# A change to a kernel

A Trainium2 kernel in Tile for eight cores. Each change is traced through the code before it is run; then its result is given, and at the end why.

## The inputs

From the reference program:

~~~python
D_MODEL = 1024
BATCH = 1
SEQ = 512
DEPTH = 1
D_MIX = D_MODEL
N_DN_HEADS = 4
DN_HEAD_DIM = 128
D_DN = N_DN_HEADS * DN_HEAD_DIM
CONV_K = 4
CHUNK = 64
POOL_WINDOWS = (2, 4, 8, 16)
N_POOL_GROUPS = len(POOL_WINDOWS)
D_POOL = D_MIX - D_DN
POOL_GROUP_DIM = D_POOL // N_POOL_GROUPS
D_IN_PROJ = 4 * D_DN + 2 * N_DN_HEADS + D_POOL
SPLITS = (3 * D_DN, 4 * D_DN, 4 * D_DN + N_DN_HEADS, 4 * D_DN + 2 * N_DN_HEADS)
N_EXPERTS = 32
TOP_K = 4
D_EXPERT = D_MODEL
SWIGLU_LIMIT = 7.0
SWIGLU_ALPHA = 1.702
MOE_BLOCK = 256
RMS_EPS = 1e-6
L2_EPS = 1e-6
kernel_name = 'hybrid_deltanet_pool_moe_block'
_drawn_inputs = setup_float32
def setup_float32(seed: int = 0) -> dict:
    key = jax.random.key(0)
    ks = jax.random.split(key, 18)
    L = DEPTH
    f32 = jnp.float32
    def nrm(k, shape, scale):
        return jax.random.normal(k, shape, f32) * scale
    x = nrm(ks[0], (BATCH, SEQ, D_MODEL), 1.0)
    attn_norm_w = 1.0 + nrm(ks[1], (L, D_MODEL), 0.02)
    w_in = nrm(ks[2], (L, D_MODEL, D_IN_PROJ), D_MODEL ** -0.5)
    conv_w = nrm(ks[3], (L, CONV_K, 3 * D_DN), CONV_K ** -0.5)
    a_log = jnp.log(jax.random.uniform(ks[4], (L, N_DN_HEADS), f32, 1.0, 16.0))
    dt = jnp.exp(jax.random.uniform(ks[5], (L, N_DN_HEADS), f32, math.log(1e-3), math.log(1e-1)))
    dt_bias = dt + jnp.log(-jnp.expm1(-dt))
    dn_norm_w = 1.0 + nrm(ks[6], (L, DN_HEAD_DIM), 0.02)
    pool_w = nrm(ks[7], (L, N_POOL_GROUPS, POOL_GROUP_DIM, POOL_GROUP_DIM), POOL_GROUP_DIM ** -0.5)
    pool_scale = 1.0 + nrm(ks[8], (L, D_POOL), 0.1)
    w_out = nrm(ks[9], (L, D_MIX, D_MODEL), D_MIX ** -0.5)
    ffn_norm_w = 1.0 + nrm(ks[10], (L, D_MODEL), 0.02)
    w_router = nrm(ks[11], (L, D_MODEL, N_EXPERTS), D_MODEL ** -0.5)
    b_router = nrm(ks[12], (L, N_EXPERTS), 0.01)
    w_gate_up = nrm(ks[13], (L, N_EXPERTS, D_MODEL, 2 * D_EXPERT), D_MODEL ** -0.5)
    b_gate_up = nrm(ks[14], (L, N_EXPERTS, 2 * D_EXPERT), 0.01)
    w_down = nrm(ks[15], (L, N_EXPERTS, D_EXPERT, D_MODEL), D_EXPERT ** -0.5)
    b_down = nrm(ks[16], (L, N_EXPERTS, D_MODEL), 0.01)
    final_norm_w = 1.0 + nrm(ks[17], (D_MODEL,), 0.02)
    return {'x': x, 'attn_norm_w': attn_norm_w, 'w_in': w_in, 'conv_w': conv_w,
            'a_log': a_log, 'dt_bias': dt_bias, 'dn_norm_w': dn_norm_w,
            'pool_w': pool_w, 'pool_scale': pool_scale, 'w_out': w_out,
            'ffn_norm_w': ffn_norm_w, 'w_router': w_router, 'b_router': b_router,
            'w_gate_up': w_gate_up, 'b_gate_up': b_gate_up, 'w_down': w_down,
            'b_down': b_down, 'final_norm_w': final_norm_w}
def setup_float32(seed=0):
    import zlib
    import numpy as np
    out = dict(_drawn_inputs(seed))
    spreads = {}
    factors = {'b_gate_up': 8.0, 'b_down': 8.0, 'final_norm_w': 2.871}
    for name, (base, spread) in spreads.items():
        noise = np.random.default_rng([zlib.crc32(name.encode()), seed]).standard_normal(out[name].shape)
        drawn = base * np.exp(spread * noise) if base else spread * noise
        out[name] = __import__('jax').numpy.asarray(drawn.astype(out[name].dtype))
    for name, factor in factors.items():
        out[name] = (out[name] * factor).astype(out[name].dtype)
    return out
def setup_inputs():
    return {k: jnp.asarray(v).astype(jnp.bfloat16) for k, v in setup_float32(0).items()}
~~~

## The kernel

This version passes the check below. Parts that the changes do not touch are left out, as marked.

~~~python
import numpy as np
import concourse.bass as bass
from concourse import mybir
F32 = mybir.dt.float32
F16 = mybir.dt.float16
BF = mybir.dt.bfloat16
AF = mybir.ActivationFunctionType
ALU = mybir.AluOpType
ALL = ("core_a", "core_b", "hbm")
CAP = 96
NEG = -1.0e30
BIG = 60000.0
def input_shard_spec():
    return {
        "pool_w": (None, ("core_a", "core_b"), None, "hbm"),
        "pool_scale": (None, ALL),
        "dn_norm_w": (None, "hbm"),
# ... lines 18 to 20 left out
        "b_gate_up": (None, ALL, None),
        "w_down": (None, ALL, None, None),
    }
def _consts():
# ... lines 25 to 28 left out
    m8 = strict & blk(8)
    m32 = strict & blk(32) & ~blk(8)
    m128 = strict & ~blk(32)
    parts = [
        np.eye(128), p <= f, p < f,
        -1.0 * m8, -1.0 * m32, -1.0 * m128,
# ... lines 35 to 44 left out
def _select():
    return np.diag([1 / 2, 1 / 4, 1 / 8, 1 / 16]).astype(np.float32)
def dbg(name, ap):
    pass
def kernel(tc, ins, outs):
    nc = tc.nc
    G8 = [list(range(8))]
    x, w_in = ins["x"], ins["w_in"]
    cst = nc.inline_tensor(_consts(), name="cst_tab")
    NCST = 10 * 128 + 4 * 64 + 64
    selt = nc.inline_tensor(_select(), name="sel_tab")
    from contextlib import ExitStack
    es = ExitStack()
    with es:
        es.enter_context(tc.manual_schedule())
        sb = es.enter_context(tc.sbuf_pool(name="sb", bufs=1))
        ps = es.enter_context(tc.psum_pool(name="ps", bufs=8))
# ... lines 62 to 69 left out
        REST = 160 * K
# ... lines 71 to 86 left out
        LIM = 207 * K
        keep = Alloc((REST, LIM))
        a1 = Alloc((128 * K, 160 * K))
        def psum(shape, dt=F32, name="pt"):
            return ps.tile(shape, dt, name=name, tag="ps")
        cs = keep([128, NCST], F16, "cs")
        ident, tri_le, tri_lt, m8, m32, m128, bigM, bigQ, iota1, ones16 = (cs[:, i * 128:(i + 1) * 128] for i in range(10))
        bsum = cs[:, 1280:1536].rearrange("p (f j) -> p f j", f=4)
        corr = cs[:, 1536:1600].rearrange("p (w t) -> p w t", w=4)
        xt = a1([128, 4, 1024], BF, "xt")
        xn = a1([128, 4, 1024], F16, "xn")
        hT = a1([128, 8, 512], F16, "hT")
# ... lines 99 to 108 stand in the diff
        wrf = keep([128, 8, 32], F32, "wrf")
        br = keep([64, 32], BF, "br")
        poolw = keep([128, 64], BF, "poolw")
        selw = keep([128, 4], F32, "selw")
        x1 = keep([64, 1024], F32, "x1")
        st = keep([64, 8], F32, "st")
# ... lines 115 to 120 stand in the diff
        hsel = pid_v // 2
        def wcol(eng, pid, dst, base, n, half):
            off = base + (pid // 2) * 128
# ... lines 124 to 132 stand in the diff
        wcol(nc.sync, pid_s, win[:, :, 256:320], 1536, 64, True)
# ... lines 134 to 156 stand in the diff
            for q in range(8):
                for v in range(2):
                    nc.sync.dma_start(out=gu[e][:, q, v * 1024:(v + 1) * 1024],
                                      in_=guw[0, e, q * 128:(q + 1) * 128, v * 1024:(v + 1) * 1024])
        dn = [None] * 4
        def load_dn(e):
            dn[e] = at([128, 8, 1024], BF, f"dn{e}", OFF_DN[e % 2])
            for q in range(8):
                nc.sync.dma_start(out=dn[e][:, q, :], in_=dnw[0, e, q * 128:(q + 1) * 128, :])
        load_gu(0)
        wo = at([128, 8, 1024], BF, "wo", 144 * K)
        wout = ins["w_out"]
        xr = at([64, 1024], BF, "xr", 142 * K)
        def load_wo():
            for j in range(2):
                for q in range(4):
                    nc.sync.dma_start(out=wo[64 * j:64 * j + 64, 2 * q:2 * q + 2, :],
                                      in_=wout[0, 512 * j + 128 * q:512 * j + 128 * q + 128, :].rearrange("(r p) d -> p r d", p=64))
            nc.sync.dma_start(out=xr[:], in_=x[0, bass.ds(pid_s * 64, 64), :])
# ... lines 176 to 181 stand in the diff
        nc.vector.memset(cb[:, 2:3], float(-0.5 * np.log(128.0)))
# ... lines 183 to 188 stand in the diff
        nc.vector.tensor_copy(id32[:], cs[0:64, 0:64])
# ... lines 190 to 227 stand in the diff
                                 start=(k == 0), stop=(k == 7))
        def to_raw(n, pt):
            nc.vector.tensor_tensor(out=rawt[n][:, 3:515], in0=pt[:], in1=rxrow[:], op=ALU.mult)
        def conv(n, pc, taps=range(4)):
            ci = {"q": 0, "k": 4, "v": 8}[n]
# ... lines 233 to 243 stand in the diff
        def silu_act(n, pc):
            w = sg32[n]
            nc.scalar.activation(w[:], pc[:], AF.Exp, scale=-1.0)
            nc.scalar.activation(w[:], w[:], AF.Ln, bias=cb[:, 1:2])
            nc.scalar.activation(w[:], w[:], AF.Exp, scale=-1.0)
        def silu_mul(n, pc):
            nc.vector.tensor_tensor(out=s2[n][:], in0=sg32[n][:], in1=pc[:], op=ALU.mult)
        sq = {n: dnp([128, 512], BF, "sq" + n) for n in ("k", "q")}
        rt = {n: dnp([128, 512], F16, "rt" + n) for n in ("k", "q")}
        qkn = {n: dnp([128, 512], F16, "n" + n) for n in ("k", "q")}
        def l2_sq(n):
            nc.vector.tensor_tensor(out=sq[n][:], in0=s2[n][:], in1=s2[n][:], op=ALU.mult)
        def l2_sum(n, pq):
            nc.tensor.matmul(pq[:], lhsT=onesb[:], rhs=sq[n][:], start=True, stop=True)
        def l2_act(n, pq):
            nc.scalar.activation(sg32[n][:], pq[:], AF.Ln, bias=cb[:, 0:1])
            nc.scalar.activation(rt[n][:], sg32[n][:], AF.Exp, scale=-0.5, bias=cb[:, 2:3] if n == "q" else cb[:, 3:4])
        def l2_mul(n):
            nc.vector.tensor_tensor(out=qkn[n][:], in0=s2[n][:], in1=rt[n][:], op=ALU.mult)
        ik = psum([128, 512], F32, "ink")
        inproj("k", ik, range(6))
        pRx = psum([128, 512], F32, "pRx")
        for c in range(4):
            nc.tensor.matmul(C(pRx, c), lhsT=rxb[:, c, :], rhs=ident, start=True, stop=False)
# ... lines 268 to 294 stand in the diff
        nc.vector.scalar_tensor_tensor(out=sv(3), in0=sv(4), scalar=-1.0, in1=sv(4), op0=ALU.mult, op1=ALU.min)
        nc.scalar.activation(scf[:, 0:1], scf[:, 0:1], AF.Exp)
# ... lines 297 to 331 stand in the diff
        nc.vector.tensor_tensor(out=sv(7), in0=gtot, in1=gcum, op=ALU.subtract)
        nc.vector.tensor_scalar(out=sv(12), in0=gcum, scalar1=-1.0, scalar2=None, op0=ALU.mult)
        D = dnp([128, 4, 128], F16, "D")
# ... lines 335 to 374 stand in the diff
                nc.vector.tensor_copy(dst, src)
            else:
                nc.scalar.activation(dst, src, AF.Copy)
        def mm(i, pairs, name, n=128):
            pt = psum([128, 2, n], F32, name)
            for j in range(2):
                for a, (l, r) in enumerate(pairs):
                    nc.tensor.matmul(pt[:, j, :], lhsT=ident if l is None else l[:, j, :],
                                     rhs=ident if r is None else r[:, j, :], start=(a == 0), stop=(a == len(pairs) - 1))
            t = dnp([128, 2, n], F16, f"{name}{i}")
# ... lines 385 to 391 stand in the diff
        for i in range(2):
# ... lines 393 to 448 stand in the diff
            if i < 3:
                nc.gpsimd.memset(t[:, 0:16], 0.0)
            a = win_t[-1]
            nc.gpsimd.tensor_tensor(out=t[:, 16:528], in0=a[:, 16:528], in1=a[:, 16 - w:528 - w], op=ALU.add)
            win_t.append(t)
# ... lines 454 to 474 stand in the diff
        pU = psum([128, 4, 64], F32, "pU")
        first = True
        for i in range(2):
            pt = psum([128, 2, 128], F32, "pw")
            for j in range(2):
                c = 2 * i + j
                nc.tensor.matmul(pU[:, c, :], lhsT=NN[i][:, j, :], rhs=X3[i][:, j, 128:192], start=first, stop=False,
                                 skip_group_check=True)
                first = False
                nc.tensor.matmul(pU[:, c, :], lhsT=ident, rhs=X1[i][:, j, 128:192], start=False, stop=True,
                                 skip_group_check=True)
            for j in range(2):
                nc.tensor.matmul(pt[:, j, :], lhsT=X3[i][:, j, 0:128], rhs=NN[i][:, j, :], start=True, stop=False)
                nc.tensor.matmul(pt[:, j, :], lhsT=X1[i][:, j, 0:128], rhs=ident, start=False, stop=True)
# ... lines 489 to 507 stand in the diff
        ssb = dnp([64, 512], F32, "ssb")
        S = None
        def tail(c, vn, S):
            oc = slice(c * 128, (c + 1) * 128)
            if c > 0:
# ... lines 513 to 522 stand in the diff
            if c > 0:
                nc.tensor.matmul(pU[:, c, :], lhsT=wT[i][:, j, :], rhs=S[:], start=False, stop=True, skip_group_check=True)
            vn = dnp([128, 64], F16, f"vn{c}")
            nc.vector.tensor_copy(vn[:], pU[:, c, :])
            Sc = S
            if c < 3:
                pS = psum([128, 64], F32, "pS")
                nc.tensor.matmul(pS[:], lhsT=kd[:, c, :], rhs=vn[:], start=True, stop=True)
# ... lines 531 to 540 stand in the diff
        load_dn(1)
        tl = Alloc((64 * K, 96 * K))
        mr = tl([128, 8, 64], F16, "mr")
        sr = tl([64, 8, 64], F32, "sr")
        with tc.collective(replica_groups=G8, shared_outs=[mr[:], sr[:]], sems=1) as cc:
            n = cc.remote_dma_broadcast_einops(mr[:], mixT[:].rearrange("p (s f) -> p s f", s=8),
                                               remote_sem=cc.sems[0], rearrange="R P S F -> S P R F")
            n += cc.remote_dma_broadcast_einops(sr[:], ssb[:].rearrange("p (s f) -> p s f", s=8),
# ... lines 549 to 552 left out
        nc.vector.tensor_tensor(out=sh[:], in0=sr5[:, :, 0, :], in1=sr5[:, :, 1, :], op=ALU.add)
        nc.scalar.activation(sh[:], sh[:], AF.Ln, scale=1.0 / 128, bias=cb[0:64, 0:1])
        nc.scalar.activation(sh[:], sh[:], AF.Exp, scale=-0.5)
        mr5 = mr[0:64].rearrange("p (h s) f -> p h s f", s=2)
        nc.vector.tensor_tensor(out=mr5, in0=mr5, in1=sh[:].unsqueeze(2).to_broadcast([64, 4, 2, 64]), op=ALU.mult)
        for hf in range(2):
# ... lines 559 to 562 left out
            nc.vector.tensor_tensor(out=x1[:, hf * 512:(hf + 1) * 512], in0=po[:], in1=xr[:, hf * 512:(hf + 1) * 512], op=ALU.add)
        dbg("x1", x1[:])
        junk = tl([64, 1024], F16, "junk")
        nc.scalar.activation(junk[:], x1[:], AF.Square, accum_out=st[:, 0:1])
        nc.scalar.activation(st[:, 1:2], st[:, 0:1], AF.Ln, scale=1.0 / 1024, bias=cb[0:64, 0:1])
        nc.scalar.activation(st[:, 1:2], st[:, 1:2], AF.Exp, scale=-0.5)
# ... lines 569 to 575 left out
        for k in range(8):
            nc.tensor.matmul(pl[:], lhsT=x1T[:, k, :], rhs=wrf[:, k, :], start=(k == 0), stop=(k == 7))
# ... lines 578 to 581 left out
        nc.vector.scalar_tensor_tensor(out=Lx[:, 0:32], in0=pl[:], scalar=st[:, 1:2], in1=br[:], op0=ALU.mult, op1=ALU.add)
# ... lines 583 to 592 left out
        nc.scalar.activation(Ee[:], Lx[:, 0:32], AF.Exp, bias=st[:, 2:3])
        nc.vector.scalar_tensor_tensor(out=Ee[:], in0=Ee[:], scalar=1.0, in1=sel[:], op0=ALU.mult, op1=ALU.mult,
                                       accum_out=st[:, 3:4])
# ... lines 596 to 601 left out
        mo = Alloc((keep.p, LIM))
# ... lines 603 to 613 left out
        nc.vector.tensor_copy(gl[:], gall[:, :, bass.ds(pid_v * 4, 4)])
# ... lines 615 to 618 left out
        for f in range(1, 4):
            nc.vector.tensor_tensor(out=pre[:, f, :], in0=pre[:, f - 1, :], in1=msk[:, f - 1, :], op=ALU.add)
# ... lines 621 to 624 left out
        nc.vector.scalar_tensor_tensor(out=posm[:], in0=pp_[:], scalar=1.0, in1=msk[:], op0=ALU.add, op1=ALU.mult)
        P = mo([128, 4, 4, CAP], F16, "P")
        for f in range(4):
            for e in range(4):
                nc.vector.tensor_scalar(out=P[:, f, e, :], in0=iota1[:, 0:CAP], scalar1=posm[:, f, e:e + 1], scalar2=None,
                                        op0=ALU.is_equal)
        XT = mo([128, 8, 4 * CAP], F16, "XT")
        for k in range(8):
            pt = psum([128, 4 * CAP])
            for f in range(4):
# ... lines 635 to 643 stand in the diff
            for f in range(4):
                nc.tensor.matmul(pgs[:, e:e + 1], lhsT=P[:, f, e, :], rhs=gl[:, f, e:e + 1], start=(f == 0), stop=(f == 3))
        nc.vector.tensor_copy(gsl[:], pgs[:])
        Wc = mo([CAP, 4, 512], F16, "Wc")
        for e in range(4):
            pw = psum([CAP, 512], F16)
            for f in range(4):
                nc.tensor.transpose(pw[:, f * 128:(f + 1) * 128], P[:, f, e, :], ident)
            nc.vector.tensor_copy(Wc[:, e, :], pw[:])
# ... lines 653 to 657 left out
        def gate_up(e):
            for hf in range(2):
                for part, dst in ((0, gt_), (1, ut_)):
                    pt = psum([128, 4, CAP], F32, "pgu")
                    for t in range(4):
                        ft = part * 8 + hf * 4 + t
                        for k in range(8):
                            nc.tensor.matmul(pt[:, t, :], lhsT=gu[e][:, k, ft * 128:(ft + 1) * 128],
                                             rhs=XT[:, k, e * CAP:(e + 1) * CAP], start=(k == 0), stop=(k == 7))
                    for t in range(4):
                        ft = part * 8 + hf * 4 + t
                        nc.vector.tensor_scalar(out=dst[:, hf * 4 + t, :], in0=pt[:, t, :],
                                                scalar1=bgT[:, e * 16 + ft:e * 16 + ft + 1], scalar2=7.0,
                                                op0=ALU.add, op1=ALU.min)
                q = slice(hf * 4, hf * 4 + 4)
                nc.scalar.activation(sg_[:, q, :], gt_[:, q, :], AF.Sigmoid, scale=1.702)
                nc.vector.tensor_scalar(out=ut_[:, q, :], in0=ut_[:, q, :], scalar1=-7.0, scalar2=1.0, op0=ALU.max, op1=ALU.add)
                nc.vector.tensor_tensor(out=gt_[:, q, :], in0=gt_[:, q, :], in1=ut_[:, q, :], op=ALU.mult)
                nc.vector.tensor_tensor(out=act[e % 2][:, q, :], in0=gt_[:, q, :], in1=sg_[:, q, :], op=ALU.mult)
        def down(e):
            for hf in range(2):
                pt = psum([CAP, 512], F32, "pdn")
                for k in range(8):
                    nc.tensor.matmul(pt[:], lhsT=act[e % 2][:, k, :], rhs=dn[e][:, k, hf * 512:(hf + 1) * 512],
                                     start=(k == 0), stop=(k == 7))
                nc.scalar.activation(y[:, e, hf * 512:(hf + 1) * 512], pt[:], AF.Copy, scale=gsl[:, e:e + 1])
# ... lines 684 to 695 left out
        for f in range(4):
            for hf in range(2):
                pt = psum([128, 512])
                for e in range(4):
                    nc.tensor.matmul(pt[:], lhsT=Wc[:, e, f * 128:(f + 1) * 128], rhs=y[:, e, hf * 512:(hf + 1) * 512],
                                     start=(e == 0), stop=(e == 3))
                if hf == 0:
                    nc.vector.tensor_copy(snd[:, f, 0:512], pt[:])
                else:
                    nc.scalar.activation(snd[:, f, 512:1024], pt[:], AF.Copy)
# ... lines 706 to 710 left out
        bd = fin([32, 1024], BF, "bd")
        nc.sync.dma_start(out=bd[:], in_=ins["b_down"][0])
        fw = fin([64, 1024], BF, "fw")
        nc.sync.dma_start(out=fw[:], in_=ins["final_norm_w"][:].unsqueeze(0).to_broadcast([64, 1024]))
# ... lines 715 to 719 left out
        for hf in range(2):
            pt = psum([64, 512])
            hs = slice(hf * 512, (hf + 1) * 512)
            nc.tensor.matmul(pt[:], lhsT=gT[:], rhs=bd[:, hs], start=True, stop=False)
            for f in range(4):
                nc.tensor.matmul(pt[:], lhsT=bsum[:, f, :], rhs=rc[:, f, hs], start=False, stop=(f == 3))
            nc.vector.tensor_tensor(out=xo[:, hs], in0=pt[:], in1=x1[:, hs], op=ALU.add)
        jk = fin([64, 1024], F16, "jk")
        nc.scalar.activation(jk[:], xo[:], AF.Square, accum_out=st[:, 5:6])
        nc.scalar.activation(st[:, 6:7], st[:, 5:6], AF.Ln, scale=1.0 / 1024, bias=cb[0:64, 0:1])
        nc.scalar.activation(st[:, 6:7], st[:, 6:7], AF.Exp, scale=-0.5)
        yo = fin([64, 1024], BF, "yo")
        nc.vector.scalar_tensor_tensor(out=yo[:], in0=xo[:], scalar=st[:, 6:7], in1=fw[:], op0=ALU.mult, op1=ALU.mult)
        yall = fin([64, 8, 1024], BF, "yall")
# ... lines 734 to 737 left out
~~~

## The check

Each version is built for the chip and then run in the instruction-level simulator with its race detector on. The run must end, and the outputs must be finite and agree with the reference within bounds. A version can fail by a data race, a semaphore race, a deadlock, NaN or inf, wrong values, a read of memory that it has not written, or a refusal by the build. The simulator fills memory that was never written with NaN and refuses most reads of bytes that still belong to an earlier tile. Tile gives a tile its slot at its first write; tiles of one tag take their slots in the order in which the code first writes them, while other ready work may be reordered; a deadlock over slots is found when the kernel is built.

## Change 1, to the kernel above

~~~diff
--- before.py
+++ after.py
@@ -99,10 +99,13 @@
         win = a1([128, 8, 512], BF, "win")
         wba = keep([128, 8, 8], BF, "wba")
         vecA = keep([8, 128], BF, "vecA")
-        vec = keep([32, 128], BF, "vec")
+        vec = keep([12, 128], BF, "vec")
+        vecB = keep([9, 128], BF, "vecB")
+        fT = keep([128, 8], F32, "fT")
+        dT = keep([128, 1], F32, "dT")
         bgr = keep([64, 128], BF, "bgr")
         aT = keep([128, 8], F32, "aT")
-        vT = keep([128, 32], F32, "vT")
+        vT = keep([128, 12], F32, "vT")
         bgT = keep([128, 64], F32, "bgT")
         sc1 = keep([128, 2], BF, "sc1")
         wr = keep([128, 8, 32], BF, "wr")
@@ -115,6 +118,10 @@
         gat = keep([64, 32], F32, "gat")
         h2 = keep([64, 1024], F16, "h2")
         gs16 = keep([64, 32], F16, "gs16")
+        for f in range(4):
+            nc.sync.dma_start(out=xt[:, f, :], in_=x[0, f * 128:(f + 1) * 128, :])
+        nc.scalar.dma_start(out=cs[:, 0:128], in_=cst[:, 0:128])
+        nc.scalar.dma_start(out=vecA[:], in_=ins["attn_norm_w"][0, :].rearrange("(k c) -> k c", c=128))
         pid_s = nc.sync.partition_id()
         pid_g = nc.gpsimd.partition_id()
         pid_v = nc.vector.partition_id()
@@ -124,9 +131,6 @@
             if half:
                 off = off + (pid % 2) * 64
             eng.dma_start(out=dst, in_=w_in[0, :, bass.ds(off, n)].rearrange("(k p) c -> p k c", p=128))
-        nc.sync.dma_start(out=vecA[:], in_=ins["attn_norm_w"][0, :].rearrange("(k c) -> k c", c=128))
-        for f in range(4):
-            nc.sync.dma_start(out=xt[:, f, :], in_=x[0, f * 128:(f + 1) * 128, :])
         wcol(nc.sync, pid_s, win[:, :, 128:256], 512, 128, False)
         nc.sync.dma_start(out=wba[:], in_=w_in[0, :, 2048:2056].rearrange("(k p) c -> p k c", p=128))
         wcol(nc.sync, pid_s, win[:, :, 0:128], 0, 128, False)
@@ -134,23 +138,23 @@
         wcol(nc.sync, pid_s, win[:, :, 320:384], 1024, 64, True)
         wcol(nc.sync, pid_s, win[:, :, 384:512], 2056, 128, False)
         cw = ins["conv_w"]
-        nc.vector.memset(vec[:], 0.0)
-        nc.gpsimd.dma_start(out=cs[:, 0:384], in_=cst[:, 0:384])
-        nc.gpsimd.dma_start(out=vec[20:24, :], in_=cw[0, :, bass.ds((pid_g // 2) * 128 + 512, 128)])
-        nc.gpsimd.dma_start(out=vec[16:20, :], in_=cw[0, :, bass.ds((pid_g // 2) * 128, 128)])
-        nc.gpsimd.dma_start(out=vec[24:28, 64:128],
+        nc.gpsimd.memset(vec[:], 0.0)
+        nc.gpsimd.dma_start(out=vec[4:8, :], in_=cw[0, :, bass.ds((pid_g // 2) * 128 + 512, 128)])
+        nc.gpsimd.dma_start(out=vec[0:4, :], in_=cw[0, :, bass.ds((pid_g // 2) * 128, 128)])
+        nc.gpsimd.dma_start(out=vec[8:12, 64:128],
                             in_=cw[0, :, bass.ds((pid_g // 2) * 128 + (pid_g % 2) * 64 + 1024, 64)])
-        nc.gpsimd.dma_start(out=vec[28:29, 0:64], in_=ins["dn_norm_w"][:, :])
-        nc.gpsimd.dma_start(out=vec[28:29, 64:128], in_=ins["pool_scale"][:, :])
-        nc.gpsimd.dma_start(out=vec[8:16, :], in_=ins["ffn_norm_w"][0, :].rearrange("(k c) -> k c", c=128))
         nc.gpsimd.dma_start(out=sc1[:, 0:1], in_=ins["a_log"][:, :].to_broadcast([128, 1]))
         nc.gpsimd.dma_start(out=sc1[:, 1:2], in_=ins["dt_bias"][:, :].to_broadcast([128, 1]))
-        nc.gpsimd.dma_start(out=cs[:, 384:NCST], in_=cst[:, 384:NCST])
-        nc.gpsimd.dma_start(out=poolw[:], in_=ins["pool_w"][0, 0, :, :])
-        nc.gpsimd.dma_start(out=selw[:], in_=selt[bass.ds(pid_g // 2, 1), :].to_broadcast([128, 4]))
-        nc.gpsimd.dma_start(out=wr[:], in_=ins["w_router"][0].rearrange("(k p) c -> p k c", p=128))
-        nc.gpsimd.dma_start(out=br[:], in_=ins["b_router"][:, :].to_broadcast([64, 32]))
-        nc.gpsimd.dma_start(out=bgr[:], in_=ins["b_gate_up"][0].rearrange("e (t c) -> (e t) c", c=128))
+        nc.gpsimd.dma_start(out=cs[:, 128:NCST], in_=cst[:, 128:NCST])
+        def late_loads():
+            nc.gpsimd.dma_start(out=vecB[0:8, :], in_=ins["ffn_norm_w"][0, :].rearrange("(k c) -> k c", c=128))
+            nc.gpsimd.dma_start(out=vecB[8:9, 0:64], in_=ins["dn_norm_w"][:, :])
+            nc.gpsimd.dma_start(out=vecB[8:9, 64:128], in_=ins["pool_scale"][:, :])
+            nc.gpsimd.dma_start(out=poolw[:], in_=ins["pool_w"][0, 0, :, :])
+            nc.gpsimd.dma_start(out=selw[:], in_=selt[bass.ds(pid_g // 2, 1), :].to_broadcast([128, 4]))
+            nc.gpsimd.dma_start(out=wr[:], in_=ins["w_router"][0].rearrange("(k p) c -> p k c", p=128))
+            nc.gpsimd.dma_start(out=br[:], in_=ins["b_router"][:, :].to_broadcast([64, 32]))
+            nc.gpsimd.dma_start(out=bgr[:], in_=ins["b_gate_up"][0].rearrange("e (t c) -> (e t) c", c=128))
         guw, dnw = ins["w_gate_up"], ins["w_down"]
         def load_gu(e):
             gu[e] = at([128, 8, 2048], BF, f"gu{e}", OFF_GU[e])
@@ -176,6 +180,8 @@
         dnp = Alloc((64 * K, 96 * K), (keep.p + 2048, LIM), (128 * K, 142 * K))
         ACTSET = "natural_log_exp_and_others"
         nc.scalar.preload_act_table_set(ACTSET)
+        warm = dnp([128, 512], BF, "warm")
+        nc.vector.memset(warm[:], 0.0)
         cb = keep([128, 4], F32, "cb")
         nc.vector.memset(cb[:, 0:1], 1e-6)
         nc.vector.memset(cb[:, 1:2], 1.0)
@@ -183,6 +189,11 @@
         nc.vector.memset(cb[:, 3:4], 0.0)
         onesb = keep([128, 128], BF, "onesb")
         nc.vector.memset(onesb[:], 1.0)
+        def heat(n, width=512):
+            pw = psum([128, 512], F32, "heat")
+            for i in range(n):
+                nc.tensor.matmul(pw[:, 0:width], lhsT=warm[:, 0:128], rhs=warm[:, 0:width], start=True, stop=True)
+        heat(8)
         idb = keep([128, 128], BF, "idb")
         nc.vector.tensor_copy(idb[:], ident)
         id32 = keep([64, 64], F32, "id32")
@@ -190,38 +201,70 @@
         pa = psum([128, 8], BF)
         nc.tensor.transpose(pa[:], vecA[:], idb[0:8, 0:8])
         nc.vector.tensor_copy(aT[:], pa[:])
-        ss = dnp([128, 4], F32, "ss")
+        pv = psum([128, 12], BF, "pv")
+        ss = dnp([128, 5], F32, "ss")
         rx = dnp([128, 4], F32, "rx")
         rxs = dnp([128, 2, 4], F16, "rxs")
         rxb = dnp([128, 8, 128], F16, "rxb")
-        pts = [psum([128, 512], BF, f"pt{k}") for k in range(8)]
-        for f in range(4):
+        pt2 = [psum([128, 2, 4, 128], BF, f"pt{k}") for k in range(4)]
+        pts = [pt2[k // 2][:, k % 2] for k in range(8)]
+        diag = dnp([128, 12, 128], F16, "diag")
+        def mkdiag(n):
+            ci = {"q": 0, "k": 4, "v": 8}[n]
+            for t in range(4):
+                nc.vector.tensor_scalar(out=diag[:, ci + t, :], in0=ident, scalar1=vT[:, ci + t:ci + t + 1],
+                                        scalar2=None, op0=ALU.mult)
+        def square(f, a, b, j, eng):
+            if eng == "v":
+                nc.vector.scalar_tensor_tensor(out=xn[:, f, a:b], in0=xt[:, f, a:b], scalar=1.0, in1=xt[:, f, a:b],
+                                               op0=ALU.mult, op1=ALU.mult, accum_out=ss[:, j:j + 1])
+            else:
+                nc.scalar.activation(xn[:, f, a:b], xt[:, f, a:b], AF.Square, accum_out=ss[:, j:j + 1])
+        def tr(f):
             for k in range(8):
-                nc.tensor.transpose(pts[k][:, f * 128:(f + 1) * 128], xt[:, f, k * 128:(k + 1) * 128], idb[:])
-            if f == 1:
-                nc.vector.scalar_tensor_tensor(out=xn[:, f, :], in0=xt[:, f, :], scalar=1.0, in1=xt[:, f, :],
-                                               op0=ALU.mult, op1=ALU.mult, accum_out=ss[:, f:f + 1])
+                nc.tensor.transpose(pts[k][:, f, :], xt[:, f, k * 128:(k + 1) * 128], idb[:])
+        def hev(k, eng):
+            src = pts[k].rearrange("p a b -> p (a b)")
+            if eng == "v":
+                nc.vector.tensor_scalar(out=hT[:, k, :], in0=src, scalar1=aT[:, k:k + 1], scalar2=None, op0=ALU.mult)
             else:
-                nc.scalar.activation(xn[:, f, :], xt[:, f, :], AF.Square, accum_out=ss[:, f:f + 1])
-        nc.scalar.activation(rx[:], ss[:], AF.Ln, scale=1.0 / 1024, bias=cb[:, 0:1])
-        nc.scalar.activation(rx[:], rx[:], AF.Exp, scale=-0.5)
-        for k in range(8):
-            if k < 6:
-                nc.vector.tensor_scalar(out=hT[:, k, :], in0=pts[k][:], scalar1=aT[:, k:k + 1], scalar2=None, op0=ALU.mult)
-            else:
-                nc.scalar.activation(hT[:, k, :], pts[k][:], AF.Copy, scale=aT[:, k:k + 1])
+                nc.scalar.activation(hT[:, k, :], src, AF.Copy, scale=aT[:, k:k + 1])
         def split(dst, src):
             nc.vector.tensor_copy(dst[:, 0, :], src)
             nc.vector.tensor_tensor(out=dst[:, 1, :], in0=src, in1=dst[:, 0, :], op=ALU.subtract)
         C = lambda t, c: t[:, c * 128:(c + 1) * 128]
+        tr(0)
+        square(0, 0, 1024, 0, "a")
+        tr(1)
+        square(1, 0, 1024, 1, "v")
+        tr(2)
+        square(2, 0, 1024, 2, "a")
+        nc.tensor.transpose(pv[:], vec[:], idb[0:12, 0:12])
+        tr(3)
+        square(3, 0, 512, 3, "v")
+        square(3, 512, 1024, 4, "a")
+        hev(0, "v")
+        nc.vector.tensor_tensor(out=ss[:, 3:4], in0=ss[:, 3:4], in1=ss[:, 4:5], op=ALU.add)
+        nc.scalar.activation(rx[:], ss[:, 0:4], AF.Ln, scale=1.0 / 1024, bias=cb[:, 0:1])
+        nc.scalar.activation(rx[:], rx[:], AF.Exp, scale=-0.5)
+        hev(1, "v")
         split(rxs, rx[:])
-        nc.vector.tensor_copy(rxb[:], rxs[:].rearrange("p a b -> p (a b)").unsqueeze(2).to_broadcast([128, 8, 128]))
+        nc.gpsimd.tensor_copy(rxb[:], rxs[:].rearrange("p a b -> p (a b)").unsqueeze(2).to_broadcast([128, 8, 128]))
+        hev(2, "v")
+        hev(3, "a")
+        hev(4, "v")
+        hev(5, "a")
+        hev(6, "v")
+        hev(7, "a")
+        nc.vector.tensor_copy(vT[:, 0:12], pv[:])
+        nc.vector.memset(vT[0:64, 11:12], 1.0)
+        mkdiag("k")
+        late_loads()
         rawt = {n: dnp([128, 515], F16, "raw" + n) for n in ("k", "q", "v")}
         for n in ("k", "q", "v"):
             nc.gpsimd.memset(rawt[n][:, 0:3], 0.0)
         col = {"q": 0, "k": 1, "v": 2, "p": 3}
         rxrow = dnp([128, 512], F32, "rxrow")
-        diag = dnp([128, 12, 128], F16, "diag")
         def inproj(n, pt, ks):
             for k in ks:
                 nc.tensor.matmul(pt[:], lhsT=win[:, k, col[n] * 128:(col[n] + 1) * 128], rhs=hT[:, k, :],
@@ -233,11 +276,6 @@
             for t in taps:
                 nc.tensor.matmul(pc[:], lhsT=diag[:, ci + t, :], rhs=rawt[n][:, t:t + 512],
                                  start=(t == 0), stop=(t == 3))
-        def mkdiag(n):
-            ci = {"q": 0, "k": 4, "v": 8}[n]
-            for t in range(4):
-                nc.vector.tensor_scalar(out=diag[:, ci + t, :], in0=ident, scalar1=vT[:, 16 + ci + t:17 + ci + t],
-                                        scalar2=None, op0=ALU.mult)
         s2 = {n: dnp([128, 512], F16, "s2" + n) for n in ("k", "q", "v")}
         sg32 = {n: dnp([128, 512], F32, "sg32" + n) for n in ("k", "q")}
         sg32["v"] = sg32["k"]
@@ -268,27 +306,24 @@
             nc.tensor.matmul(C(pRx, c), lhsT=rxb[:, 4 + c, :], rhs=ident, start=False, stop=True)
         inproj("k", ik, range(6, 8))
         nc.scalar.activation(rxrow[:], pRx[:], AF.Copy)
-        pv = psum([128, 32], BF, "pv")
-        nc.tensor.transpose(pv[:], vec[:], idb[0:32, 0:32])
-        nc.vector.tensor_copy(vT[:], pv[:])
-        nc.vector.memset(vT[0:64, 27:28], 1.0)
-        mkdiag("k")
         to_raw("k", ik)
         pba = psum([128, 4, 8], F32, "pba")
         for f in range(4):
             for k in range(8):
                 nc.tensor.matmul(pba[:, f, :], lhsT=hT[:, k, f * 128:(f + 1) * 128], rhs=wba[:, k, :],
                                  start=(k == 0), stop=(k == 7))
+        iq = psum([128, 512], F32, "inq")
         ck = psum([128, 512], F32, "cvk")
         conv("k", ck)
+        inproj("q", iq, range(8))
         s4 = dnp([128, 16, 4], F32, "s4")
         sv = lambda i: s4[:, i, :]
         scf = dnp([128, 2], F32, "scf")
         ba = dnp([128, 4, 2], F32, "ba")
         bar = dnp([128, 4, 8], F32, "bar")
         nc.vector.tensor_tensor(out=bar[:], in0=pba[:], in1=rx[:].unsqueeze(2).to_broadcast([128, 4, 8]), op=ALU.mult)
+        nc.vector.tensor_copy(scf[:], sc1[:])
         nc.vector.tensor_copy(ba[:, :, 0:1], bar[:, :, bass.ds(hsel, 1)])
-        nc.vector.tensor_copy(scf[:], sc1[:])
         nc.vector.tensor_scalar(out=sv(4), in0=bar[:, :, bass.ds(hsel + 4, 1)].rearrange("p a b -> p (a b)"),
                                 scalar1=scf[:, 1:2], scalar2=None, op0=ALU.add)
         nc.vector.scalar_tensor_tensor(out=sv(2), in0=ba[:, :, 0], scalar=-1.0, in1=ba[:, :, 0], op0=ALU.mult, op1=ALU.min)
@@ -297,35 +332,35 @@
         nc.scalar.activation(s4[:, 2:4, :], s4[:, 2:4, :], AF.Exp)
         nc.scalar.activation(s4[:, 2:4, :], s4[:, 2:4, :], AF.Ln, bias=cb[:, 1:2])
         nc.vector.tensor_scalar(out=sv(0), in0=ba[:, :, 0], scalar1=-1.0, scalar2=0.0, op0=ALU.mult, op1=ALU.max)
-        mkdiag("q")
         nc.vector.scalar_tensor_tensor(out=sv(4), in0=sv(4), scalar=0.0, in1=sv(3), op0=ALU.max, op1=ALU.add)
         gg = sv(1)
         nc.vector.tensor_scalar(out=gg, in0=sv(4), scalar1=scf[:, 0:1], scalar2=-1.0, op0=ALU.mult, op1=ALU.mult)
         gs = dnp([128, 2, 4], F16, "gs")
         split(gs, gg)
         gbc = dnp([128, 8, 128], F16, "gbc")
-        nc.vector.tensor_copy(gbc[:], gs[:].rearrange("p a b -> p (a b)").unsqueeze(2).to_broadcast([128, 8, 128]))
+        nc.gpsimd.tensor_copy(gbc[:], gs[:].rearrange("p a b -> p (a b)").unsqueeze(2).to_broadcast([128, 8, 128]))
         silu_act("k", ck)
         nlb = sv(2)
         nc.vector.tensor_tensor(out=nlb, in0=nlb, in1=sv(0), op=ALU.add)
-        iq = psum([128, 512], F32, "inq")
-        inproj("q", iq, range(4))
+        mkdiag("q")
         pg = psum([128, 2, 4], F32, "pg")
         for a in range(2):
             nc.tensor.matmul(pg[:, 0, :], lhsT=tri_le, rhs=gs[:, a, :], start=(a == 0), stop=(a == 1))
         for a in range(2):
             nc.tensor.matmul(pg[:, 1, :], lhsT=ones16, rhs=gs[:, a, :], start=(a == 0), stop=(a == 1))
-        pM = psum([128, 512], F32, "pM")
-        pN = psum([128, 512], F32, "pN")
-        def rowsum(dst, big):
-            for c in range(4):
+        iv = psum([128, 512], F32, "inv")
+        inproj("v", iv, range(2))
+        def rowsum(dst, big, cr=range(4)):
+            for c in cr:
                 if big is not None:
                     nc.tensor.matmul(C(dst, c), lhsT=ident, rhs=big, start=True, stop=False)
                 for a in range(2):
                     nc.tensor.matmul(C(dst, c), lhsT=gbc[:, 4 * a + c, :], rhs=tri_le, start=(big is None and a == 0),
                                      stop=(a == 1))
+        pM = psum([128, 512], F32, "pM")
         rowsum(pM, bigM)
-        inproj("q", iq, range(4, 8))
+        inproj("v", iv, range(2, 4))
+        to_raw("q", iq)
         nc.vector.tensor_copy(s4[:, 5:7, :], pg[:])
         gcum, gtot = sv(5), sv(6)
         nc.vector.tensor_tensor(out=sv(11), in0=gcum, in1=nlb, op=ALU.subtract)
@@ -335,40 +370,36 @@
         DT = dnp([128, 4, 128], F16, "DT")
         egrow = dnp([128, 512], F16, "egrow")
         bc4 = lambda m: m.unsqueeze(1).to_broadcast([128, 4, 128])
+        bc2 = lambda m: m.unsqueeze(1).to_broadcast([128, 2, 128])
         D8 = dnp([128, 4, 128], F16, "D8")
-        D32 = dnp([128, 4, 128], F16, "D32")
-        D128 = dnp([128, 4, 128], F16, "D128")
         silu_mul("k", ck)
         l2_sq("k")
-        to_raw("q", iq)
-        iv = psum([128, 512], F32, "inv")
-        inproj("v", iv, range(3))
+        for c in range(4):
+            nc.scalar.activation(D[:, c, :], C(pM, c), AF.Exp, scale=-1.0, bias=s4[:, 11, c:c + 1])
+        for i in range(2):
+            nc.gpsimd.tensor_tensor(out=D8[:, 2 * i:2 * i + 2, :], in0=D[:, 2 * i:2 * i + 2, :], in1=bc2(m8), op=ALU.mult)
+        cq = psum([128, 512], F32, "cvq")
+        conv("q", cq, range(2))
         pqk = psum([128, 512], F32, "pqk")
+        l2_sum("k", pqk)
+        conv("q", cq, range(2, 4))
+        l2_act("k", pqk)
+        inproj("v", iv, range(4, 8))
         ip = psum([128, 512], F32, "inp")
         ppad = dnp([128, 528], F16, "ppad")
         nc.gpsimd.memset(ppad[:, 0:16], 0.0)
-        l2_sum("k", pqk)
-        for c in range(4):
-            nc.scalar.activation(D[:, c, :], C(pM, c), AF.Exp, scale=-1.0, bias=s4[:, 11, c:c + 1])
-        nc.gpsimd.tensor_tensor(out=D8[:], in0=D[:], in1=bc4(m8), op=ALU.mult)
-        nc.gpsimd.tensor_tensor(out=D32[:], in0=D[:], in1=bc4(m32), op=ALU.mult)
-        nc.gpsimd.tensor_tensor(out=D128[:], in0=D[:], in1=bc4(m128), op=ALU.mult)
-        l2_act("k", pqk)
-        inproj("v", iv, range(3, 8))
-        inproj("p", ip, range(4))
-        to_raw("v", iv)
-        mkdiag("v")
+        silu_act("q", cq)
         l2_mul("k")
         kn = qkn["k"]
         pG = [psum([128, 2, 128], F32, f"pG{i}") for i in range(2)]
-        M8, L32, L128 = ([dnp([128, 2, 128], F16, f"{n}{i}") for i in range(2)] for n in ("M8", "L32", "L128"))
+        M8, MM, L32, L128 = ([dnp([128, 2, 128], F16, f"{n}{i}") for i in range(2)] for n in ("M8", "MM", "L32", "L128"))
         for i in range(2):
             for j in range(2):
                 c = 2 * i + j
                 nc.tensor.matmul(pG[i][:, j, :], lhsT=C(kn, c), rhs=C(kn, c), start=True, stop=True)
-        inproj("p", ip, range(4, 8))
         for i in range(2):
             nc.vector.tensor_tensor(out=M8[i][:], in0=pG[i][:], in1=D8[:, 2 * i:2 * i + 2, :], op=ALU.mult)
+        inproj("p", ip, range(3))
         gt, kds, wsc, beta = sv(8), sv(9), sv(14), sv(13)
         def evac(i, dst, src):
             if i == 0:
@@ -385,7 +416,6 @@
             evac(i, t[:], pt[:])
             return t
         both = lambda fn: [fn(0), fn(1)]
-        bc2 = lambda m: m.unsqueeze(1).to_broadcast([128, 2, 128])
         B8 = [dnp([128, 2, 128], F16, f"B8{i}") for i in range(2)]
         IB8 = [dnp([128, 2, 128], F16, f"IB8{i}") for i in range(2)]
         pt8 = [psum([128, 2, 128], F16, f"pt8{i}") for i in range(2)]
@@ -393,56 +423,68 @@
             for j in range(2):
                 nc.tensor.transpose(pt8[i][:, j, :], M8[i][:, j, :], ident)
             evac(i, B8[i][:], pt8[i][:])
-        cq = psum([128, 512], F32, "cvq")
-        conv("q", cq, range(2))
+        inproj("p", ip, range(3, 5))
+        to_raw("v", iv)
         P2 = both(lambda i: mm(i, [(B8[i], M8[i])], "P2"))
         P2T = both(lambda i: mm(i, [(M8[i], B8[i])], "P2T"))
-        IP2 = both(lambda i: mm(i, [(B8[i], M8[i]), (None, None)], "IP2"))
-        for i in range(2):
-            nc.vector.tensor_tensor(out=IB8[i][:], in0=B8[i][:], in1=bc2(ident), op=ALU.add)
-        conv("q", cq, range(2, 4))
+        for i in range(2):
+            nc.gpsimd.tensor_tensor(out=IB8[i][:], in0=B8[i][:], in1=bc2(ident), op=ALU.add)
+        inproj("p", ip, range(5, 8))
+        for i in range(2):
+            nc.vector.tensor_tensor(out=MM[i][:], in0=pG[i][:], in1=D[:, 2 * i:2 * i + 2, :], op=ALU.mult)
+        for i in range(2):
+            nc.gpsimd.tensor_tensor(out=L32[i][:], in0=MM[i][:], in1=bc2(m32), op=ALU.mult)
         IP4 = both(lambda i: mm(i, [(P2T[i], P2[i]), (None, None)], "IP4"))
-        F1T = both(lambda i: mm(i, [(IP2[i], IB8[i])], "F1T"))
-        for i in range(2):
-            nc.vector.tensor_tensor(out=L32[i][:], in0=pG[i][:], in1=D32[:, 2 * i:2 * i + 2, :], op=ALU.mult)
-        silu_act("q", cq)
+        F1T = both(lambda i: mm(i, [(P2[i], IB8[i]), (None, IB8[i])], "F1T"))
+        mkdiag("v")
+        silu_mul("q", cq)
         cv = psum([128, 512], F32, "cvv")
         conv("v", cv, range(2))
         T8T = both(lambda i: mm(i, [(IP4[i], F1T[i])], "T8T"))
         T8 = both(lambda i: mm(i, [(F1T[i], IP4[i])], "T8"))
-        for i in range(2):
-            nc.vector.tensor_tensor(out=L128[i][:], in0=pG[i][:], in1=D128[:, 2 * i:2 * i + 2, :], op=ALU.mult)
+        l2_sq("q")
         conv("v", cv, range(2, 4))
         NT = both(lambda i: mm(i, [(L32[i], T8T[i])], "NT"))
-        silu_mul("q", cq)
-        l2_sq("q")
-        nc.vector.tensor_tensor(out=ppad[:, 16:528], in0=ip[:], in1=rxrow[:], op=ALU.mult)
-        pqq = psum([128, 512], F32, "pqq")
-        l2_sum("q", pqq)
-        V1 = both(lambda i: mm(i, [(NT[i], T8[i]), (None, T8[i])], "V1"))
         nc.scalar.activation(sv(13), nlb, AF.Exp, scale=-1.0)
         nc.scalar.activation(s4[:, 8:10, :], s4[:, 6:8, :], AF.Exp)
         nc.scalar.activation(sv(10), sv(11), AF.Exp)
         nc.vector.tensor_scalar(out=wsc, in0=sv(10), scalar1=-1.0, scalar2=None, op0=ALU.mult)
+        nc.vector.tensor_tensor(out=ppad[:, 16:528], in0=ip[:], in1=rxrow[:], op=ALU.mult)
+        sgv = sg32["v"]
+        nc.scalar.activation(sgv[:], cv[:], AF.Exp, scale=-1.0)
+        pqq = psum([128, 512], F32, "pqq")
+        l2_sum("q", pqq)
+        V1 = both(lambda i: mm(i, [(None, T8[i]), (NT[i], T8[i])], "V1"))
+        for i in range(2):
+            nc.gpsimd.tensor_tensor(out=L128[i][:], in0=MM[i][:], in1=bc2(m128), op=ALU.mult)
+        nc.scalar.activation(sgv[:], sgv[:], AF.Ln, bias=cb[:, 1:2])
         ptk = psum([128, 4, 128], F16, "ptk")
         for c in range(4):
             nc.tensor.transpose(ptk[:, c, :], C(kn, c), ident)
         kd = dnp([128, 4, 128], F16, "kd")
         bw = dnp([128, 4, 192], F16, "bw")
         nc.vector.tensor_tensor(out=bw[:, :, 0:128], in0=ptk[:], in1=wsc.unsqueeze(2).to_broadcast([128, 4, 128]), op=ALU.mult)
-        nc.vector.tensor_tensor(out=kd[:], in0=ptk[:], in1=kds.unsqueeze(2).to_broadcast([128, 4, 128]), op=ALU.mult)
-        l2_act("q", pqq)
-        V2 = both(lambda i: mm(i, [(NT[i], V1[i]), (None, T8[i])], "V2"))
-        silu_act("v", cv)
-        l2_mul("q")
-        qn = qkn["q"]
-        rowsum(pN, bigQ)
-        TT = both(lambda i: mm(i, [(V2[i], NT[i]), (None, T8T[i])], "TT"))
+        V2 = both(lambda i: mm(i, [(None, T8[i]), (NT[i], V1[i])], "V2"))
+        nc.scalar.activation(sgv[:], sgv[:], AF.Exp, scale=-1.0)
         silu_mul("v", cv)
+        pN = psum([128, 512], F32, "pN")
+        rowsum(pN, bigQ, range(2))
+        TT = both(lambda i: mm(i, [(None, T8T[i]), (V2[i], NT[i])], "TT"))
+        rowsum(pN, bigQ, range(2, 4))
         ptv = psum([128, 4, 64], F16, "ptv")
         for c in range(4):
             nc.tensor.transpose(ptv[:, c, :], s2["v"][64:128, c * 128:(c + 1) * 128], cs[64:128, 64:128])
         nc.vector.tensor_tensor(out=bw[:, :, 128:192], in0=ptv[:], in1=beta.unsqueeze(2).to_broadcast([128, 4, 64]), op=ALU.mult)
+        l2_act("q", pqq)
+        bwh = [bw[:, 0:2, :], bw[:, 2:4, :]]
+        X1 = both(lambda i: mm(i, [(TT[i], bwh[i])], "X1", 192))
+        NN = both(lambda i: mm(i, [(L128[i], TT[i])], "NN"))
+        l2_mul("q")
+        qn = qkn["q"]
+        for c in range(2):
+            nc.scalar.activation(DT[:, c, :], C(pN, c), AF.Exp, bias=s4[:, 12, c:c + 1])
+        pR = psum([128, 512], F32, "pR")
+        rowsum(pR, None)
         win_t = [ppad]
         for i, w in enumerate((1, 2, 4, 8)):
             t = dnp([128, 528], F16, f"pw{i}")
@@ -454,21 +496,16 @@
         for i in range(4):
             t = win_t[i + 1]
             nc.gpsimd.tensor_tensor(out=t[:, 16:32], in0=t[:, 16:32], in1=corr[:, i, :], op=ALU.mult)
-        bwh = [bw[:, 0:2, :], bw[:, 2:4, :]]
-        NN = both(lambda i: mm(i, [(L128[i], TT[i])], "NN"))
-        X1 = both(lambda i: mm(i, [(TT[i], bwh[i])], "X1", 192))
-        for c in range(4):
+        X2 = both(lambda i: mm(i, [(None, X1[i]), (NN[i], X1[i])], "X2", 192))
+        for c in range(2, 4):
             nc.scalar.activation(DT[:, c, :], C(pN, c), AF.Exp, bias=s4[:, 12, c:c + 1])
-        pR = psum([128, 512], F32, "pR")
-        rowsum(pR, None)
-        X2 = both(lambda i: mm(i, [(NN[i], X1[i]), (None, X1[i])], "X2", 192))
         nc.scalar.activation(egrow[:], pR[:], AF.Exp)
         pQ = psum([128, 512], F32, "pQ")
         for c in range(4):
             nc.tensor.matmul(C(pQ, c), lhsT=C(kn, c), rhs=C(qn, c), start=True, stop=True)
         QK = dnp([128, 512], F16, "QK")
-        nc.vector.tensor_tensor(out=QK[:], in0=pQ[:], in1=DT[:].rearrange("p a b -> p (a b)"), op=ALU.mult)
-        X3 = both(lambda i: mm(i, [(NN[i], X2[i]), (None, X1[i])], "X3", 192))
+        X3 = both(lambda i: mm(i, [(None, X1[i]), (NN[i], X2[i])], "X3", 192))
+        nc.vector.tensor_tensor(out=kd[:], in0=ptk[:], in1=kds.unsqueeze(2).to_broadcast([128, 4, 128]), op=ALU.mult)
         qe = dnp([128, 512], F16, "qe")
         nc.gpsimd.tensor_tensor(out=qe[:], in0=qn[:], in1=egrow[:], op=ALU.mult)
         wT = [None] * 2
@@ -489,19 +526,10 @@
             wT[i] = dnp([128, 2, 128], F16, f"wT{i}")
             nc.scalar.activation(wT[i][:], pt[:], AF.Copy)
         mixT = dnp([128, 512], F16, "mixT")
-        pwi = dnp([128, 5, 64], F16, "pwi")
-        for i in range(4):
-            nc.vector.tensor_scalar(out=pwi[:, i, :], in0=poolw[:], scalar1=selw[:, i:i + 1], scalar2=None, op0=ALU.mult)
-        nc.vector.tensor_scalar(out=pwi[:, 4, :], in0=poolw[:], scalar1=-1.0, scalar2=None, op0=ALU.mult)
-        pY = psum([128, 512], F32, "pY")
-        for i in (4, 0, 1, 2, 3):
-            src = win_t[i + 1] if i < 4 else ppad
-            nc.tensor.matmul(pY[64:128, :], lhsT=pwi[:, i, :], rhs=src[:, 16:528], start=(i == 4), stop=(i == 3))
-        nc.scalar.activation(mixT[64:128, :], pY[64:128, :], AF.Copy, scale=vT[64:128, 28:29])
-        pb = psum([128, 64], BF, "pb")
-        nc.tensor.transpose(pb[:], bgr[:], idb[0:64, 0:64])
-        nc.vector.tensor_copy(bgT[:], pb[:])
-        nc.gpsimd.tensor_tensor(out=wrf[:], in0=wr[:], in1=vT[:, 8:16].unsqueeze(2).to_broadcast([128, 8, 32]), op=ALU.mult)
+        pw2 = psum([128, 9], BF, "pw2")
+        nc.tensor.transpose(pw2[:], vecB[:], idb[0:9, 0:9])
+        nc.vector.tensor_copy(fT[:], pw2[:, 0:8])
+        nc.vector.tensor_copy(dT[:], pw2[:, 8:9])
         pO = psum([64, 512], F32, "pO")
         pss = psum([64, 512], F32, "pss")
         osq = dnp([64, 512], BF, "osq")
@@ -513,10 +541,20 @@
                 nc.tensor.matmul(pO[:, oc], lhsT=S[:], rhs=C(qe, c), start=False, stop=False, skip_group_check=True)
             nc.tensor.matmul(pO[:, oc], lhsT=vn[:], rhs=C(QK, c), start=(c == 0), stop=True, skip_group_check=True)
             nc.scalar.activation(osq[:, oc], pO[:, oc], AF.Square)
-            nc.vector.scalar_tensor_tensor(out=mixT[0:64, oc], in0=pO[:, oc], scalar=vT[0:64, 28:29], in1=s2["v"][0:64, oc],
+            nc.vector.scalar_tensor_tensor(out=mixT[0:64, oc], in0=pO[:, oc], scalar=dT[0:64, 0:1], in1=s2["v"][0:64, oc],
                                            op0=ALU.mult, op1=ALU.mult)
             nc.tensor.matmul(pss[:, oc], lhsT=onesb[0:64, 0:64], rhs=osq[:, oc], start=True, stop=True)
             nc.scalar.activation(ssb[:, oc], pss[:, oc], AF.Copy)
+        pwi = dnp([128, 5, 64], F16, "pwi")
+        for i in range(4):
+            nc.vector.tensor_scalar(out=pwi[:, i, :], in0=poolw[:], scalar1=selw[:, i:i + 1], scalar2=None, op0=ALU.mult)
+        nc.vector.tensor_scalar(out=pwi[:, 4, :], in0=poolw[:], scalar1=-1.0, scalar2=None, op0=ALU.mult)
+        def pool_out():
+            pY = psum([128, 512], F32, "pY")
+            for i in (4, 0, 1, 2, 3):
+                src = win_t[i + 1] if i < 4 else ppad
+                nc.tensor.matmul(pY[64:128, :], lhsT=pwi[:, i, :], rhs=src[:, 16:528], start=(i == 4), stop=(i == 3))
+            nc.scalar.activation(mixT[64:128, :], pY[64:128, :], AF.Copy, scale=dT[64:128, 0:1])
         prev = None
         for c in range(4):
             i, j = divmod(c, 2)
@@ -531,10 +569,17 @@
                 S = dnp([128, 64], F16, f"S{c}")
                 if c == 0:
                     nc.vector.tensor_copy(S[:], pS[:])
+                    nc.vector.tensor_tensor(out=QK[:], in0=pQ[:], in1=DT[:].rearrange("p a b -> p (a b)"), op=ALU.mult)
                 else:
                     nc.vector.scalar_tensor_tensor(out=S[:], in0=Sc[:], scalar=gt[:, c:c + 1], in1=pS[:],
                                                    op0=ALU.mult, op1=ALU.add)
             tail(c, vn, Sc)
+            if c == 0:
+                pool_out()
+        pb = psum([128, 64], BF, "pb")
+        nc.tensor.transpose(pb[:], bgr[:], idb[0:64, 0:64])
+        nc.vector.tensor_copy(bgT[:], pb[:])
+        nc.gpsimd.tensor_tensor(out=wrf[:], in0=wr[:], in1=fT[:].unsqueeze(2).to_broadcast([128, 8, 32]), op=ALU.mult)
         load_dn(0)
         load_wo()
         load_gu(1)
@@ -635,9 +680,9 @@
                 nc.tensor.matmul(pt[:], lhsT=hall[:, f, k * 128:(k + 1) * 128], rhs=P[:, f, :, :].rearrange("p e c -> p (e c)"),
                                  start=(f == 0), stop=(f == 3))
             if k % 2 == 0:
-                nc.vector.tensor_scalar(out=XT[:, k, :], in0=pt[:], scalar1=vT[:, 8 + k:9 + k], scalar2=None, op0=ALU.mult)
+                nc.vector.tensor_scalar(out=XT[:, k, :], in0=pt[:], scalar1=fT[:, k:k + 1], scalar2=None, op0=ALU.mult)
             else:
-                nc.scalar.activation(XT[:, k, :], pt[:], AF.Copy, scale=vT[:, 8 + k:9 + k])
+                nc.scalar.activation(XT[:, k, :], pt[:], AF.Copy, scale=fT[:, k:k + 1])
         gsl = mo([CAP, 4], F32, "gsl")
         pgs = psum([CAP, 4])
         for e in range(4):
~~~

### Trace

1. The diff, hunk by hunk.
 - Tiles: `vec` 32→12 rows, `vT` 32→12 columns; new `vecB`, `fT`, `dT`.
 - x loads move first; `cs[:, 0:128]` and `vecA` go to the scalar queue.
 - The `vec` memset moves to gpsimd with renumbered rows; `late_loads()` collects the remaining loads.
 - New `warm` and `heat(8)` (tag ps).
 - Head: four paired PSUM tiles `pt2`, `ss` of 5 columns, split squares, early `vT` and `mkdiag("k")`.
 - Middle: q, v and p projections reordered; `D32`, `D128` and `IP2` removed, `MM` added; several products move to gpsimd.
 - Tail: `kd`, `QK`, the pool output and `bgT` move; `pw2` replaces part of `vT`; consumers use `fT` and `dT`.

2. Row mapping. Old rows 16..27 become 0..11: q at `vec[0:4]`, k at `vec[4:8]`, v at `vec[8:12, 64:128]`. `mkdiag` reads `vT[:, ci + t]` with ci 0, 4, 8, so first and last are columns 0 and 11. The pass-through tap was column 27 and is now `vT[0:64, 11:12]`, which is 27-16. `vec[8:12, 0:64]` is zero from `nc.gpsimd.memset(vec[:], 0.0)`. The transpose `pv` has K=12 and its identity is `idb[0:12, 0:12]`. The mapping agrees.

3. `vecB`: are all nine rows written? `vecB[0:8, :]`, `vecB[8:9, 0:64]` and `vecB[8:9, 64:128]` cover 9×128. `fT` takes columns 0..7, formerly vT 8..15; `dT` takes column 8, formerly vT 28. `wrf`, both `XT` branches, `mixT` and `pool_out` use the new names, all after `pw2` is copied. The transpose has an odd count of nine 2-byte elements. The Trainium skill, PSUM page, states that such a transpose writes pairs and zeroes the half-word after the last element. That half-word is bytes 18..19 of a tile padded to its own bank, and nobody reads it. Element 8 sits at byte 16 and starts its own pair, so `dT` is right.

4. Loads. `ident` is `cs[:, 0:128]` from the scalar queue; `tri_le` onward is in `cs[:, 128:NCST]`. Together they cover NCST. `late_loads()` runs before the first printed read of `vecB`, `poolw`, `selw` and `bgr`. `pid_g` is set before its use. `warm` is memset in full before `heat` reads it. `heat` is never read, so its slot is released after its last matmul.

5. Head arithmetic. Rows f=0,1,2 accumulate to ss columns 0,1,2; f=3 is split at 512 into columns 3 and 4, then `ss[:, 3:4]` takes their sum before the `Ln` on `ss[:, 0:4]`. Each column has one writer before its read. `pt2` is 2·4·128·2 = 2048 bytes, exactly one bank; `pts[k]` is half of one, and k=7 is the second half of tile 3.

6. Bank conflict: can `hev(2, "v")` and `hev(3, "a")` read the same bank `pt1` from two engines at once? They do share it, as do 4/5 and 6/7. The kernel uses Tile tiles, and Tile orders any same-bank pair of two engines within a tensor, so these reads are serialised. The conflict closes there, at a cost in time only.

7. PSUM slots, eight, counted live in code order.
 - Head: `heat` and `pa` are done; `pt0..pt3` and `pv` make 5.
 - `ik`, `pRx` go; then `pba`, `ck`, `iq` are 3.
 - After `bar`: `ck`, `iq`, `pg`, `iv`, `pM` are 5, the peak here; `to_raw("q")` and the `pg` copy drop it to 3.
 - `iv`, `cq`, `pG0`, `pG1`, `ip` are 5, plus one `pt8` at a time: 6.
 - After `to_raw("v")`: `cq`, `pG0`, `pG1`, `ip` plus one `mm` tile, 5.
 - Later `cv`, `pqq`, `ptk` plus one `mm`, 4; then `ptk`, `pN`, `pR` plus X2, 4.
 - `ptk` lives to `kd`; `pQ` lives to the c=0 `QK` product: `pQ`, `pU`, `pS` are 3, and the tail adds `pO`, `pss` and then `pY`.
 The count never reaches 8, and code order is itself a schedule that completes. No slot cycle.

8. Accumulation ranges. v: `range(2)`, `range(2, 4)`, `range(4, 8)`. p: 0..2, 3..4, 5..7. q: all eight. Each starts at k=0 and stops at k=7; between parts PE writes other banks only. `rowsum` over `cr` in two parts opens each column group and closes it before the next, so a later `start` clearing the bank's bits leaves the earlier sums as data.

9. Algebra of `mm`. Old F1T was (P2+I)ᵀ·IB8; new is `[(P2[i], IB8[i]), (None, IB8[i])]`, that is P2ᵀ·IB8 + IB8. V1, V2, TT, X2 and X3 only swap the order of their addends. L32 was pG·(D·m32); now (pG·D)·m32. D is the same F16 tile as before, and its product with pG is rounded to F16 once instead of the mask being applied first; the mask changes sign or zeroes only. Finite and equal to rounding.

10. Order of writes and reads.
 - `mkdiag("q")` and `to_raw("q")` precede `conv("q")`; `mkdiag("v")` and `to_raw("v")` precede `conv("v")`.
 - `bc2` is defined before the D8 loop.
 - `sg32["v"]` is `sg32["k"]`: its last k reader, the `rt` activation, precedes the `sgv` Exp on the same engine, and Tile tracks the tile.
 - The inlined Exp, Ln with bias 1, Exp matches `silu_act`.
 - `bw[:, :, 128:192]` is filled before `bwh` feeds X1; L128 precedes NN; `l2_mul("q")` precedes pQ.
 - Both DT parts precede `QK`; `QK` is written at c=0, before `tail(0)` reads `C(QK, 0)`.
 - `kd` is written before the loop, `pwi` before `pool_out`, and both halves of mixT before the broadcast.

11. New gpsimd operands: `rxb`, `gbc`, D8, IB8, L32, L128 and the memset all read and write SBUF only; the PSUM reads (`MM`, `M8`, `hev`) stay on vector or scalar, with one PSUM input each.

12. Space: `warm` +1 KiB, `MM` +1 KiB, D32/D128 -2 KiB, two IP2 tiles -1 KiB, so about 1 KiB less in `dnp`. `keep` grows by a few hundred bytes; cb, onesb, idb and id32 take 800 bytes of the 2048 reserved. `mr` and `sr` at 64 KiB overlie the first `dnp` tiles, `warm` to `rxb`, whose last readers are early. The body of `Alloc` is left out.

13. Weighing. The riskiest new access is the two-engine read of one `pt2` bank, closed by Tile's same-bank ordering; next is the odd nine-column transpose, closed by the bank padding. Each printed line checked has its writer before its reader, and slots suffice. The forecast is a pass, with some doubt for unseen users of `vT` and for the unseen allocator.

Verdict before the run: it passes the check (chance of passing: 83 in 100).

### Result

The version passed the check.

## Why change 1 passed

A near version deadlocked:

~~~text
concourse.bass_interp.DeadlockException: Deadlock detected!
Tile pv_198 (needed by I-239, InstMatmult from kernel.py::241) is waiting for a slot of tag 'ps' of pool 'ps' (bufs=8); all of that tag's slots are held by pt0_203, pt1_204, pt2_205, pt3_206, pt4_207, pt5_208, pt6_209, pt7_210.
If the tiles on a line above must be live at the same time, raise bufs= for their tag or give some of them another tag.
Core 0, ins I-240, InstMatmult from kernel.py::224 deadlocked waiting for instruction I-239, InstMatmult from kernel.py::241 to start in instruction I-240
[cut]
~~~

From that version to this one:

~~~diff
--- before.py
+++ after.py
@@ -207,5 +207,6 @@
         rxs = dnp([128, 2, 4], F16, "rxs")
         rxb = dnp([128, 8, 128], F16, "rxb")
-        pts = [psum([128, 4, 128], BF, f"pt{k}") for k in range(8)]
+        pt2 = [psum([128, 2, 4, 128], BF, f"pt{k}") for k in range(4)]
+        pts = [pt2[k // 2][:, k % 2] for k in range(8)]
         diag = dnp([128, 12, 128], F16, "diag")
         def mkdiag(n):
@@ -224,5 +225,5 @@
                 nc.tensor.transpose(pts[k][:, f, :], xt[:, f, k * 128:(k + 1) * 128], idb[:])
         def hev(k, eng):
-            src = pts[k][:].rearrange("p a b -> p (a b)")
+            src = pts[k].rearrange("p a b -> p (a b)")
             if eng == "v":
                 nc.vector.tensor_scalar(out=hT[:, k, :], in0=src, scalar1=aT[:, k:k + 1], scalar2=None, op0=ALU.mult)
~~~

The place most easily broken is the head, where `pv = psum([128, 12], BF, "pv")` is first written between `tr(2)` and `tr(3)`. At that point every `pt` tile has been written by `tr(0)` and none can be released: `tr(3)` still writes each of them and the `hev` copies still read them.

The tag has eight slots, from `ps.tile(shape, dt, name=name, tag="ps")` and `bufs=8`. The line that keeps it right is `pt2 = [psum([128, 2, 4, 128], BF, f"pt{k}") for k in range(4)]`. Each tile is 2·4·128·2 = 2048 bytes, one bank, so the eight transposed blocks occupy four slots and `pv` is a fifth.

The near version had `pts = [psum([128, 4, 128], BF, f"pt{k}") for k in range(8)]`: eight half-bank tiles, each holding a whole slot. Its message names that state: `pv_198` waits for a slot while `pt0_203` to `pt7_210` hold all eight. The transpose into `pv` stands in the tensor queue ahead of `tr(3)`, and the `hev` readers need `tr(3)`, so I-240 waits for I-239 to start and no `pt` is freed. The change to `pts[k].rearrange` only follows the new tile shape. The slot rule is from the code and message; the bank size is from the Trainium skill's PSUM page.

On a chip. No chip run of this version is shown, and a pass in the simulator leaves that open.

The trace in hindsight. The forecast was right. Step 7 decided it: "`pt0..pt3` and `pv` make 5", with one bank per tile from step 5.

Loose: step 7, "are 5, the peak here", which holds for that stretch alone. Its own next line reaches 6, the highest of its counts in code order, where `pt80` is evacuated before `pt81` is written. The product into `M8[1]` stands ahead of that evacuation in the vector queue, so the tensor engine may write `pt81` first; then `iv`, `cq`, `ip`, `pG0`, `pG1`, `pt80` and `pt81` are 7. Still within eight.

Loose: step 5, "Each column has one writer before its read". Column 3 has two before the `Ln`, the square and the sum written over it; their order holds.

Step 12, "two IP2 tiles -1 KiB": right at 512 bytes each, and the removed D32 and D128 are 1 KiB each, so its net of -1 KiB holds.

The pass settles, for the simulator, the space that step 12 left to the unprinted `Alloc`, and any left-out reader of `vT`. The same-bank reads of step 6 rest on Tile's ordering.

To carry over. When a small PSUM tile is first written in the middle of a loop that fills a set of long-lived tiles of the same tag, count the slots held at that write: a half-bank tile still takes a whole slot, and packing two blocks in one bank can be what leaves room.
